# A change to a kernel

A Trainium2 kernel in Tile. Each change is traced through the code before it is run; then its result is given, and at the end why.

## The inputs

From the reference program:

~~~python
D_MODEL = 1024
BATCH = 1
SEQ = 512
DEPTH = 1
D_MIX = 1024
GDN_HEADS = 4
GDN_HEAD_DIM = 128
GDN_WIDTH = 512
GDN_CONV = 4
GDN_CHUNK = 64
DSA_HEADS = 4
DSA_HEAD_DIM = 64
DSA_WIDTH = 256
DSA_Q_RANK = 256
DSA_KV_RANK = 128
IDX_HEADS = 4
IDX_DIM = 64
DSA_TOPK_MAX = 256
Q_BLOCK = 128
CONV_CH = 256
CONV_WIDTH = 31
MEM_LEN = 256
XA_HEADS = 4
XA_HEAD_DIM = 128
XA_WIDTH = 512
D_FF = 4 * D_MODEL
EPS = 1e-6
IN_SPLITS = (3 * GDN_WIDTH, GDN_WIDTH, GDN_HEADS, GDN_HEADS,
             DSA_Q_RANK, DSA_KV_RANK, IDX_DIM, IDX_HEADS, 2 * CONV_CH)
N_IN = 3 * GDN_WIDTH + GDN_WIDTH + 2 * GDN_HEADS + DSA_Q_RANK + DSA_KV_RANK + IDX_DIM + IDX_HEADS + 2 * CONV_CH
CHUNK = 64
CONV_WIDTH_2 = D_MODEL
CONV_GROUPS = 16
CONV_K = 3
LRU_WIDTH = D_MODEL
LRU_HEADS = 16
LRU_HEAD_DIM = LRU_WIDTH // LRU_HEADS
LRU_CONV_K = 4
LRU_C = 8.0
D_FF_2 = ((-(-8 * D_MODEL // 3)) + 255) // 256 * 256
RMS_EPS = 1e-6
IN_TOTAL = sum(IN_WIDTHS)
_drawn_inputs = setup_inputs
def setup_inputs(seed=0):
    out = dict(first_inputs(seed))
    for name, value in second_inputs(seed + 1).items():
        if name != "x":
            out[name + "_2"] = value
    return out
def setup_inputs(seed=0):
    import zlib
    import numpy as np
    out = dict(_drawn_inputs(seed))
    spreads = {}
    factors = {'norm_mix': 2.742,
     'gdn_norm': 5.854,
     'dsa_q_norm': 8.0,
     'dsa_k_norm': 8.0,
     'conv_dw_b': 3.782,
     'conv_ln_g': 7.198,
     'conv_ln_b': 6.812,
     'norm_mem': 8.0,
     'norm_cross': 8.0,
     'xa_q_norm': 8.0,
     'xa_k_norm': 8.0,
     'norm_mlp': 2.82,
     'ln1_g_2': 3.825,
     'conv_b_b_2': 12.574,
     'lru_ba_2': 64.0,
     'lru_bx_2': 49.001,
     'gate_bias_2': 8.0,
     'ln2_g_2': 21.993}
    for name, (base, spread) in spreads.items():
        noise = np.random.default_rng([zlib.crc32(name.encode()), seed]).standard_normal(out[name].shape)
        drawn = base * np.exp(spread * noise) if base else spread * noise
        out[name] = __import__('jax').numpy.asarray(drawn.astype(out[name].dtype))
    for name, factor in factors.items():
        out[name] = (out[name] * factor).astype(out[name].dtype)
    return out
~~~

## The kernel

This version passes the check below. Parts that the changes do not touch are left out, as marked.

~~~python
import numpy as np
import concourse.bass as bass
import concourse.tile as tile
from concourse import mybir
F32 = mybir.dt.float32
F32R = mybir.dt.float32r
I32 = mybir.dt.int32
AF = mybir.ActivationFunctionType
ALU = mybir.AluOpType
AX = mybir.AxisListType
P = 128
T = 512
NB = T // P
KD = 8
M = 256
EPS = 1e-6
H = 4
NEG = -1.0e30
LOW = -1.0e38
GONE = -3.0e38
VEC = {}
_nv = 0
for _n, _w in (("norm_mix", 8), ("norm_mem", 8), ("norm_cross", 8), ("norm_mlp", 8), ("ln1", 8), ("ln2", 8),
               ("final", 8), ("gconv", 48), ("gnorm", 1), ("alog", 4), ("dtb", 4), ("dqn", 1), ("dkn", 1),
               ("cdw", 62), ("cdb", 2), ("clg", 2), ("clb", 2), ("xqn", 1), ("xkn", 1), ("ca", 24), ("cb", 32),
               ("cbb", 8), ("lba", 8), ("lbx", 8), ("lam", 8), ("gba", 8), ("gbb", 8)):
    VEC[_n] = (_nv, _w)
    _nv += _w
NVEC = _nv
C_ID, C_ONE, C_UP, C_GM, C_CB, C_CS, C_SEL = 0, 128, 256, 384, 512, 640, 768
C_HALF = 896
NCST = 898
FF2 = 2816
NSLOT = 77
NMM, NGT = 3, 5
def consts():
    c = np.zeros((P, NCST), np.float32)
    i = np.arange(P)
    c[:, C_ID:C_ID + P] = np.eye(P)
    c[:, C_ONE:C_ONE + P] = 1.0
    up = i[:, None] <= i[None, :]
    c[:, C_UP:C_UP + P] = up
    c[:, C_GM:C_GM + P] = np.where(up, -NEG, NEG)
    low = i[None, :] <= i[:, None]
    c[:, C_CB:C_CB + P] = np.where(low, 0.0, NEG)
    c[:, C_CS:C_CS + P] = np.where(low, 3.0e38, LOW)
    c[:64, C_HALF] = 1.0
    c[64:, C_HALF + 1] = 1.0
    c[:64, C_SEL:C_SEL + 64] = np.eye(64)
    c[:64, C_SEL + 64:C_SEL + 128] = np.eye(64)
    m = np.zeros((P, 8, P), np.int32)
    for l in range(7):
        b = i >> l
        m[:, l] = (b[:, None] % 2 == 1) & (b[None, :] == b[:, None] - 1)
    m[:, 7] = m[:, 0].T
    return c, m
def pack_w(w, cols):
    k, n = w.shape
    return np.ascontiguousarray(w.reshape(k // P, P, n // cols, cols // P, P).transpose(2, 1, 3, 0, 4)) \
        .reshape(n // cols, P, -1)
def pack_k(w, cols):
    k, n = w.shape
    return np.ascontiguousarray(w.reshape(k // P, P, n // cols, cols).transpose(2, 1, 0, 3)).reshape(n // cols, P, -1)
def lay_out(inp):
    g = {k: np.asarray(v) for k, v in inp.items()}
    f = np.float32
    a = {}
    def act(x):
        return np.ascontiguousarray(x.T.reshape(KD, P, -1).transpose(1, 0, 2))
    a["x"] = act(g["x"][0])
    a["mem"] = act(g["mem"][0])
# ... lines 72 to 89 left out
    w = g["w_in_2"][0]
    b_a, c_a, x_a, x_b, g_b, ga, gb = [w[:, i * 1024:(i + 1) * 1024] for i in range(7)]
    cx = np.concatenate([c_a.reshape(1024, 8, 1, P), x_a.reshape(1024, 8, 1, P)], axis=2).reshape(1024, 2048)
    a["w_in2"] = pack_w(np.concatenate([x_b, g_b, gb, cx, b_a, ga], axis=1), 256)
    for n in ("w_out_a_2", "w_out_b_2", "w_o_2"):
        a[n] = pack_w(g[n][0], 256)
# ... lines 96 to 108 left out
    def put(name, arr):
        o, n = VEC[name]
        v[:, o:o + n] = arr
# ... lines 112 to 121 left out
    put("cdw", g["conv_dw"][0].reshape(31, 2, P).transpose(2, 1, 0).reshape(P, 62))
    put("ca", g["conv_a_w_2"][0].reshape(3, 8, P).transpose(2, 1, 0).reshape(P, 24))
    put("cb", g["conv_b_w_2"][0].reshape(4, 8, P).transpose(2, 1, 0).reshape(P, 32))
    put("alog", np.broadcast_to(g["gdn_a_log"][0], (P, 4)))
# ... lines 126 to 129 left out
    a["cst"], a["msk"] = consts()
    return a
class Net:
    def __init__(self, nc, tc, aps):
        self.nc, self.tc, self.a = nc, tc, aps
        self.n = 0
    def t(self, pool, tag, shape=(P, T), dt=F32, bufs=None):
        self.n += 1
        kw = {} if bufs is None else {"bufs": bufs}
        return pool.tile(list(shape), dt, name=f"{tag}_{self.n}", tag=tag, **kw)
    def slot(self, tag, w=T, dt=F32):
        self.n += 1
        return self.slots.tile([P, T], dt, name=f"{tag}_{self.n}", tag="slot", bufs=NSLOT)[:, :w]
    def ps(self, tag="gt"):
        self.n += 1
        return self.psum.tile([P, T], F32, name=f"{tag}_{self.n}", tag=tag, bufs={"mm": NMM, "gt": NGT}[tag])
    def sm(self, tag, n, bufs=2):
        return self.t(self.small, tag, (P, n), F32, bufs)
    def vec(self, name, j=0, n=1):
        o = VEC[name][0] + j
        return self.vecs[:, o:o + n]
    def cst_(self, off, n=P):
        return self.cst[:, off:off + n]
    def split(self, src, scale=None, tag="hl", w=T):
        nc = self.nc
        hi, lo = self.slot(tag + "h", w, F32R), self.slot(tag + "l", w, F32R)
        if scale is None:
            nc.scalar.copy(hi, src)
            nc.vector.tensor_sub(lo, src, hi.bitcast(F32))
        else:
            nc.scalar.mul(hi, src, scale)
            nc.vector.scalar_tensor_tensor(lo, src, scale, hi.bitcast(F32), op0=ALU.mult, op1=ALU.subtract)
        return hi, lo
    def weight(self, src, size):
        nc = self.nc
        st = self.t(self.wp, "ws", (P, 2048), bufs=2)[:, :size]
        nc.sync.dma_start(st, src)
        r = []
        cut = -(-size // (2 * P)) * P
        for j in range(2):
            s = st[:, j * cut:min(size, (j + 1) * cut)]
            hi = self.t(self.wp, "wh", (P, 1024), F32R, bufs=2)[:, :s.shape[1]]
            lo = self.t(self.wp, "wl", (P, 1024), F32R, bufs=2)[:, :s.shape[1]]
            nc.scalar.copy(hi, s)
            nc.vector.tensor_sub(lo, s, hi.bitcast(F32))
            r.append((hi, lo))
        return r
    def mm3(self, ps, wh, wl, xh, xl, start, stop):
        mm = self.nc.tensor.matmul
        mm(ps, wh, xh, start=start, stop=False)
        mm(ps, wh, xl, start=False, stop=False)
        mm(ps, wl, xh, start=False, stop=stop)
    def linear(self, src, kt, cols, xs, evac, order=None):
        nt = cols // P
        order = order or range(kt)
        for c in range(src.shape[0]):
            w = self.weight(src[c], kt * cols)
            for j in range(nt):
                ps = self.ps("mm")
                for n, k in enumerate(order):
                    g, o = divmod((j * kt + k) * P, -(-kt * cols // (2 * P)) * P)
                    wh, wl = w[g]
                    s = slice(o, o + P)
                    self.mm3(ps, wh[:, s], wl[:, s], xs[k][0], xs[k][1], n == 0, n == kt - 1)
                evac(c * nt + j, ps)
    def rsqrt(self, x, scale, eps, w):
        nc = self.nc
        t = self.sm("rs_t", 32, 3)[:, :w]
        y = self.sm("rs_y", 32, 6)[:, :w]
        b = self.sm("rs_b", 32, 3)[:, :w]
        nc.vector.tensor_scalar(t, x, scale, eps, op0=ALU.mult, op1=ALU.add)
        nc.vector.tensor_scalar(y.bitcast(I32), t.bitcast(I32), -0.5, float(0x5f3759df), op0=ALU.mult, op1=ALU.add)
        nc.vector.tensor_scalar(t, t, -0.5, None, op0=ALU.mult)
        for _ in range(3):
            nc.vector.tensor_mul(b, y, y)
            nc.vector.tensor_mul(b, b, t)
            nc.vector.scalar_tensor_tensor(y, b, 1.5, y, op0=ALU.add, op1=ALU.mult)
        return y
    def bcast(self, cols, ps):
        for b, c in enumerate(cols):
            self.nc.tensor.matmul(ps[:, b * P:(b + 1) * P], c.to_broadcast([P, P]), self.cst_(C_ID),
                                  start=True, stop=True)
    def tokens(self, sq, ps, nb=NB):
        for b in range(nb):
            self.nc.tensor.matmul(ps[:, b:b + 1], sq[:, b * P:(b + 1) * P], self.cst_(C_ONE, 1),
                                  start=True, stop=True)
    def flip(self, ps, x, nb=NB):
        for b in range(nb):
            s = slice(b * P, (b + 1) * P)
            self.nc.tensor.transpose(ps[:, s], x[:, s], self.cst_(C_ID))
    def row_sums(self, ps, nb, out):
        for b in range(nb):
            s = self.t(self.small, "rsq", (P, P), F32, 2)
            self.nc.scalar.activation(s, ps[:, b * P:(b + 1) * P], AF.Square, accum_out=out[:, b:b + 1])
    def rms_start(self):
        self.acc = None
    def rms_add(self, x, w=T, eng=None):
        nc = self.nc
        s = self.slot("sq", w)
        nc.scalar.activation(s, x, AF.Square)
        if self.acc is None:
            self.acc = s
        else:
            (eng or nc.gpsimd).tensor_add(s, self.acc, s)
            self.acc = s
    def rms(self, n=T):
        ps = self.ps()
        self.tokens(self.acc, ps, n // P)
        return self.rsqrt(ps[:, :n // P], 1.0 / 1024, EPS, n // P)
    def rms_bc(self, n=T):
        y = self.rms(n)
        ps = self.ps()
        self.bcast([y[:, b:b + 1] for b in range(n // P)], ps)
        r = self.slot("rstd", n)
        self.nc.scalar.copy(r, ps[:, :n])
        return y, r
    def finish(self, i, gain):
        if i == 0:
            self.rms_start()
            self.xg = [None] * KD
        if gain is not None:
            self.xg[i] = self.split(self.x[i], self.vec(gain, i), tag="xg")
        self.rms_add(self.x[i], eng=self.nc.vector if i == KD - 1 else None)
    def build(self, out):
        tc = self.tc
        with tc.tile_pool(name="cpool", bufs=1) as self.cp, tc.tile_pool(name="wpool", bufs=2) as self.wp, \
                tc.tile_pool(name="slots", bufs=1) as self.slots, tc.tile_pool(name="small", bufs=2) as self.small, \
                tc.tile_pool(name="psum", bufs=1, space=bass.MemoryType.PSUM) as self.psum:
            self.first()
            self.second(out)
    def load_x(self):
        x = []
        for k in range(KD):
            t = self.slot("x")
            self.nc.scalar.dma_start(t, self.a["x"][:, k, :])
            x.append(t)
        return x
    def first(self):
        nc, tc = self.nc, self.tc
# ... lines 269 to 280 left out
        for k in range(KD):
            self.rms_add(x[k], eng=nc.vector)
        _, rstd = self.rms_bc()
        xn = []
        for k in range(KD):
            n = self.slot("xn")
            nc.vector.scalar_tensor_tensor(n, x[k], self.vec("norm_mix", k), rstd, op0=ALU.mult, op1=ALU.mult)
            xn.append(self.split(n, tag="xn"))
        y = self.mix(xn)
        with tc.issue_after(self.late.ins):
            self.x = self.load_x()
        def add_x(i, ps):
            nc.vector.tensor_add(self.x[i], ps, self.x[i])
            self.finish(i, "norm_cross")
        self.linear(self.a["w_out"], KD, 256, y, add_x, order=(6, 7, 4, 5, 0, 1, 2, 3))
        self.cross()
        self.mlp()
    def memory(self, mem):
        nc = self.nc
        mm = nc.tensor.matmul
        mg = []
        self.rms_start()
        for k in range(KD):
            if k % 2 == 0:
                hi, lo = self.slot("mgh", T, F32R), self.slot("mgl", T, F32R)
            s = slice(k % 2 * M, k % 2 * M + M)
            g = self.vec("norm_mem", k)
            nc.scalar.mul(hi[:, s], mem[k], g)
            nc.vector.scalar_tensor_tensor(lo[:, s], mem[k], g, hi[:, s].bitcast(F32), op0=ALU.mult, op1=ALU.subtract)
            mg.append((hi[:, s], lo[:, s]))
        for k in range(KD):
            self.rms_add(mem[k], M)
        rm = self.t(self.cp, "rm", (P, 2), F32, 1)
        nc.vector.tensor_copy(rm, self.rms(M))
        gg = self.t(self.cp, "xgg", (P, 1), F32, 1)
        nc.vector.tensor_mul(gg, self.vec("xqn"), self.vec("xkn"))
        raw = [self.slot(f"kr{j}") for j in range(2)]
        self.vx = [self.slot(f"vx{j}") for j in range(2)]
        ss = self.t(self.cp, "kss", (P, 8), F32, 1)
        def proj(src, evac):
            for c in range(2):
                w = self.weight(src[c], KD * 256)
                for j in range(2):
                    ps = self.ps("mm")
                    s = slice(j * P, (j + 1) * P)
                    for k in range(KD):
                        wh, wl = w[k // 4]
                        cs = slice(k % 4 * 256, (k % 4 + 1) * 256)
                        mm(ps[:, :M], mg[k][0][:, s], wh[:, cs], start=k == 0, stop=False)
                        mm(ps[:, :M], mg[k][0][:, s], wl[:, cs], start=False, stop=False)
                        mm(ps[:, :M], mg[k][1][:, s], wh[:, cs], start=False, stop=k == KD - 1)
                    evac(c, j, ps)
        def k_evac(c, j, ps):
            nc.scalar.mul(raw[j][:, c * 256:(c + 1) * 256], ps[:, :256], rm[:, j:j + 1])
            self.row_sums(raw[j][:, c * 256:(c + 1) * 256], 2, ss[:, j * 4 + 2 * c:j * 4 + 2 * c + 2])
        def v_evac(c, j, ps):
            nc.scalar.mul(self.vx[j][:, c * 256:(c + 1) * 256], ps[:, :256], rm[:, j:j + 1])
        proj(self.a["wk"], k_evac)
        proj(self.a["wv"], v_evac)
        r = self.rsqrt(ss, 1.0 / P, EPS, 8)
        for j in range(2):
            for h in range(H):
                s = slice(h * P, (h + 1) * P)
                nc.vector.tensor_scalar(raw[j][:, s], raw[j][:, s], r[:, j * 4 + h:j * 4 + h + 1], None, op0=ALU.mult)
        self.kx = [self.slot(f"kx{i}") for i in range(2)]
        for h in range(H):
            ps = self.ps()
            for j in range(2):
                nc.tensor.transpose(ps[:, j * P:(j + 1) * P], raw[j][:, h * P:(h + 1) * P], self.cst_(C_ID))
            nc.scalar.mul(self.kx[h // 2][:, h % 2 * M:h % 2 * M + M], ps[:, :M], gg)
    def mix(self, xn):
        nc, tc = self.nc, self.tc
        with tc.tile_pool(name="gdn", bufs=1) as self.gp:
            y = [None] * 8
            self.msk = self.t(self.gp, "msk", (P, 8, P), I32, 1)
            nc.scalar.dma_start(self.msk, self.a["msk"])
            idn = self.cst_(C_ID)[:, None, :].to_broadcast([P, NB, P])
            self.B = []
            for l in range(8):
                self.B.append(self.slot("B"))
                nc.gpsimd.tensor_copy(self.B[l].rearrange("p (b i) -> p b i", b=NB), idn)
            self.cq = []
            th = []
            qkv = {}
            self.cpad = []
            def evac(i, ps):
                if i == 0:
                    self.kab = self.slot("kab")
                    nc.scalar.copy(self.kab, ps)
                    self.gates()
                elif i < 4:
                    c = self.slot("cq")
                    nc.scalar.copy(c, ps)
                    self.cq.append(c)
                    if i == 3:
                        self.dsa_proj()
                        self.dsa_scores()
                elif 8 <= i < 10:
                    t = self.slot("th")
                    nc.scalar.activation(t, ps, AF.Tanh, scale=0.5)
                    th.append(t)
                elif 10 <= i < 12:
                    j = i - 10
                    pad = self.t(self.gp, f"cpad{j}", (P, T + 30), F32, 1)
                    nc.gpsimd.memset(pad[:, 0:30], 0.0)
                    nc.vector.scalar_tensor_tensor(pad[:, 30:], th[j], 1.0, ps, op0=ALU.add, op1=ALU.mult)
                    self.cpad.append(pad)
                    if j == 1:
                        self.conv_taps(0)
                else:
                    h, s = divmod(i - 4 if i < 8 else i - 8, 4)
                    if s < 3:
                        qkv[h, s] = self.gdn_conv(h, s, ps)
                        if s == 2:
                            qkv[h] = self.gdn_solve(h, qkv[h, 0], qkv[h, 1], qkv[h, 2])
                    else:
                        z = self.slot("z")
                        self.late = nc.scalar.activation(z, ps, AF.Silu)
                        y[h] = self.gdn_scan(h, z, qkv[h])
                        if h < 3:
                            self.dsa_select(h + 1)
                        if h == 1:
                            self.conv_taps(1)
                        if h == 2:
                            y[6], y[7] = self.conv_norm()
            self.linear(self.a["w_in"], KD, 256, xn, evac)
            y[4], y[5] = self.dsa_attend()
            return [self.split(t, tag="y") for t in y]
    def gates(self):
        nc = self.nc
        ps = self.ps()
# ... lines 412 to 414 left out
        tk = ps[:, :256].rearrange("p (b c) -> p b c", b=NB)
        sp = lambda tag, n=16: self.t(self.gp, tag, (P, n), F32, 1)
        ab = sp("ab", 48)
        abv = ab.rearrange("p (b c) -> p b c", b=NB)
# ... lines 419 to 433 left out
        nc.scalar.activation(v3(eb), abv[:, :, 4:8], AF.Exp, scale=-1.0)
        l = self.log1p(e, 16, self.gp)
        nc.vector.tensor_scalar(a, a, 0.0, None, op0=ALU.max)
        nc.vector.tensor_add(a, a, l)
# ... lines 438 to 454 left out
        nc.scalar.activation(self.el, ps2[:, 16:32], AF.Exp)
    def log1p(self, e, n, pool):
        nc = self.nc
        w, d, l, z = (self.t(pool, f"l1_{c}", (P, n), F32, 1) for c in "wdlz")
# ... lines 459 to 469 left out
    def taps(self, out, pad, w, k, bias):
        nc = self.nc
        nc.vector.tensor_scalar(out, pad[:, 0:T], w[:, 0:1], bias, op0=ALU.mult, op1=ALU.add)
        for j in range(1, k):
            nc.vector.scalar_tensor_tensor(out, pad[:, j:j + T], w[:, j:j + 1], out, op0=ALU.mult, op1=ALU.add)
    def short_conv(self, out, x, w, k, bias=0.0):
        nc = self.nc
        nc.scalar.activation(out, x, AF.Identity, scale=w[:, k - 1:k], bias=bias)
        for d in range(1, k):
            nc.vector.scalar_tensor_tensor(out[:, d:], x[:, :T - d], w[:, k - 1 - d:k - d], out[:, d:],
                                           op0=ALU.mult, op1=ALU.add)
    def gdn_conv(self, h, s, ps):
        c = self.slot("qkv")
        self.short_conv(c, ps, self.vec("gconv", (s * 4 + h) * 4, 4), 4)
        self.nc.scalar.activation(c, c, AF.Silu)
        return c
    def gdn_solve(self, h, q, k, v):
        nc = self.nc
        mm = nc.tensor.matmul
# ... lines 489 to 505 left out
        kbe, kdc, vb = self.slot("kbe"), self.slot("kdc"), self.slot("vb")
# ... lines 507 to 516 left out
        gam, qe = self.slot("gam"), self.slot("qe")
# ... lines 518 to 521 left out
        nc.scalar.activation(qe, db, AF.Exp)
        nc.vector.tensor_mul(qe, qe, q)
        kq = self.ps()
        for b in range(NB):
            mm(kq[:, sl[b]], k[:, sl[b]], q[:, sl[b]], start=True, stop=True)
        kk = self.ps()
        for b in range(NB):
            mm(kk[:, sl[b]], k[:, sl[b]], k[:, sl[b]], start=True, stop=True)
        qk = self.slot("qk")
        for b in range(NB):
            nc.vector.scalar_tensor_tensor(qk[:, sl[b]], kq[:, sl[b]], rk[:, b:b + 1], gam[:, sl[b]],
                                           op0=ALU.mult, op1=ALU.mult)
        cb = self.ps()
        self.bcast([c1[:, b:b + 1] for b in range(NB)], cb)
        nc.vector.tensor_mul(gam, gam, cb)
        at = self.slot("at")
        for b in range(NB):
            nc.vector.scalar_tensor_tensor(at[:, sl[b]], kk[:, sl[b]], rk[:, b:b + 1], gam[:, sl[b]],
                                           op0=ALU.mult, op1=ALU.mult)
        v4 = lambda t: t.rearrange("p (b i) -> p b i", b=NB)
        mk = lambda l: self.msk[:, l:l + 1, :].to_broadcast([P, NB, P])
        E, D = self.B[7], None
        nc.vector.copy_predicated(v4(E), mk(7), v4(at))
        for l in range(7):
            pp = self.ps()
            for b in range(NB):
                mm(pp[:, sl[b]], at[:, sl[b]], self.cst_(C_ID) if l == 0 else D[:, sl[b]], start=True, stop=True)
            B = self.B[l]
            nc.vector.copy_predicated(v4(B), mk(l), v4(pp))
            if l == 0:
                D = B
                continue
            if l < 6:
# ... lines 555 to 557 left out
                D = self.slot("D")
# ... lines 559 to 562 left out
            E = self.slot("E")
            nc.vector.tensor_copy(E, pe)
        pw = self.ps()
        for b in range(NB):
            mm(pw[:, sl[b]], kbe[:, sl[b]], E[:, sl[b]], start=True, stop=True)
        wt = self.slot("wt")
        nc.scalar.copy(wt, pw)
        return rq, qe, qk, kdc, vb, E, wt
    def gdn_scan(self, h, z, parts):
        nc = self.nc
        mm = nc.tensor.matmul
        rq, qe, qk, kdc, vb, E, wt = parts
        col = lambda t, b: t[:, b * 4 + h:b * 4 + h + 1]
        u, o = self.ps(), self.ps()
        vn, sums = self.slot("vn"), self.sm("oss", 4)
        S = None
        for b in range(NB):
            s = slice(b * P, (b + 1) * P)
            mm(u[:, s], E[:, s], vb[:, s], start=True, stop=b == 0)
            if b:
                mm(u[:, s], wt[:, s], S, start=False, stop=True)
            nc.vector.tensor_copy(vn[:, s], u[:, s])
            if b < NB - 1:
                ps = self.ps()
                mm(ps[:, 0:P], kdc[:, s], vn[:, s], start=True, stop=True)
            if b:
                mm(o[:, s], qe[:, s], S, start=True, stop=False)
            mm(o[:, s], qk[:, s], vn[:, s], start=b == 0, stop=True)
            if b < NB - 1:
                S2 = self.t(self.gp, "S", (P, P), F32, 4)
                if b:
                    nc.vector.scalar_tensor_tensor(S2, S, col(self.el, b), ps[:, 0:P], op0=ALU.mult, op1=ALU.add)
                else:
                    nc.vector.tensor_copy(S2, ps[:, 0:P])
                S = S2
# ... lines 598 to 602 left out
        nc.vector.tensor_mul(r, r, rq)
        on = self.slot("on")
        for b in range(NB):
            s = slice(b * P, (b + 1) * P)
            nc.scalar.mul(on[:, s], o[:, s], r[:, b:b + 1])
        ps = self.ps()
        self.flip(ps, on)
        y = self.slot("y")
        nc.vector.scalar_tensor_tensor(y, ps, self.vec("gnorm"), z, op0=ALU.mult, op1=ALU.mult)
        return y
    def conv_taps(self, j):
        nc = self.nc
        if j == 0:
            self.hw = self.t(self.gp, "cdwh", (P, 62), F32, 1)
            nc.vector.tensor_scalar(self.hw, self.vec("cdw", 0, 62), 0.5, None, op0=ALU.mult)
            self.cvo = []
        o = self.slot("cvo")
        self.taps(o, self.cpad[j], self.hw[:, 31 * j:31 * j + 31], 31, self.vec("cdb", j))
        self.cvo.append(o)
    def conv_norm(self):
        nc = self.nc
        y = [self.slot("y") for _ in range(2)]
        for e in range(2):
            ps = self.ps()
            for b in range(2):
                for j in range(2):
                    t = (2 * e + b) * P
                    nc.tensor.transpose(ps[:, (2 * b + j) * P:(2 * b + j + 1) * P], self.cvo[j][:, t:t + P],
                                        self.cst_(C_ID))
            n = self.slot("cn")
            for b in range(2):
                st, mv = self.sm("bst", 6), self.sm("bmv", 2)
                c = slice(2 * b * P, 2 * (b + 1) * P)
                nc.vector.bn_stats(st, ps[:, c])
                nc.vector.bn_aggr(mv, st)
                r = self.rsqrt(mv[:, 1:2], 1.0, EPS, 1)
                nc.vector.tensor_scalar(n[:, c], ps[:, c], mv[:, 0:1], r, op0=ALU.subtract, op1=ALU.mult)
            pt = self.ps()
            for j in range(2):
                for b in range(2):
                    nc.tensor.transpose(pt[:, (2 * j + b) * P:(2 * j + b + 1) * P],
                                        n[:, (2 * b + j) * P:(2 * b + j + 1) * P], self.cst_(C_ID))
            for j in range(2):
                nc.scalar.activation(y[j][:, 2 * e * P:2 * (e + 1) * P], pt[:, 2 * j * P:2 * (j + 1) * P], AF.Silu,
                                     scale=self.vec("clg", j), bias=self.vec("clb", j))
        return y
    def dsa_proj(self):
        nc = self.nc
        W = {}
        for n, w in (("w_qb", 512), ("w_qi", 512), ("w_kvb", 192)):
# ... lines 653 to 655 left out
        mm = nc.tensor.matmul
        self.qd, self.qi = [], []
        ss = self.t(self.gp, "dss", (P, 20), F32, 1)
        for n, dst in (("w_qi", self.qi), ("w_qb", self.qd)):
            for j in range(2):
                ps = self.ps("mm")
# ... lines 662 to 666 left out
        ps = self.ps("mm")
        mm(ps, self.cst[0:64, C_SEL:C_SEL + P], self.kab[0:64, :], start=True, stop=True)
        self.ki = self.slot("kidx")
        nc.scalar.copy(self.ki, ps)
        self.kdn = self.slot("kdn")
        pk = self.ps("mm")
        mm(pk, W["w_kvb"][:, 0:P], ckv, start=True, stop=True)
        nc.scalar.copy(self.kdn, pk)
        sq = [self.slot("dsq") for _ in range(3)]
        for j in range(2):
            nc.scalar.activation(sq[j], self.qd[j], AF.Square)
        nc.scalar.activation(sq[2], self.kdn, AF.Square)
        pt = self.ps()
        for b in range(NB):
            t = slice(b * P, (b + 1) * P)
            for j in range(2):
                c = b * 4 + 2 * j
                mm(pt[:, c:c + 2], sq[j][:, t], self.cst_(C_HALF, 2), start=True, stop=True)
            mm(pt[:, 16 + b:17 + b], sq[2][:, t], self.cst_(C_HALF, 1), start=True, stop=True)
        r = self.rsqrt(pt[:, 0:20], 1.0 / 64, EPS, 20)
        self.rqd = self.t(self.gp, "rqd", (P, 16), F32, 1)
        nc.vector.tensor_scalar(self.rqd, r[:, 0:16], 0.125, None, op0=ALU.mult)
        bc = self.ps()
        self.bcast([r[:, 16 + b:17 + b] for b in range(NB)], bc)
        gg = self.t(self.gp, "dgg", (P, 1), F32, 1)
        nc.vector.tensor_mul(gg, self.vec("dqn"), self.vec("dkn"))
        nc.vector.scalar_tensor_tensor(self.kdn, self.kdn, gg, bc, op0=ALU.mult, op1=ALU.mult)
        pv = self.ps()
        for b in range(NB):
            mm(pv[:, b * 64:(b + 1) * 64], ckv[:, b * P:(b + 1) * P], W["w_kvb"][:, P:P + 64],
               start=True, stop=True)
        self.vd = self.slot("vd", 256)
        nc.scalar.copy(self.vd, pv[:, 0:256])
    def dsa_scores(self):
        nc = self.nc
        self.bias = {}
        for b in range(1, NB):
            n = (b + 1) * P
            t = slice(b * P, (b + 1) * P)
            sc = self.slot("sc", n)
            for h in range(H):
                e = slice(64 * (h % 2), 64 * (h % 2) + 64)
                ps = self.ps()
                nc.tensor.matmul(ps[:, :n], self.qi[h // 2][e, t], self.ki[e, 0:n], start=True, stop=True)
                r = self.slot("rl", n)
                nc.scalar.activation(r, ps[:, :n], AF.Relu)
                w = self.widx[:, b * 4 + h:b * 4 + h + 1]
                if h == 0:
                    nc.vector.tensor_scalar(sc, r, w, None, op0=ALU.mult)
                else:
                    nc.vector.scalar_tensor_tensor(sc, r, w, sc, op0=ALU.mult, op1=ALU.add)
            nc.vector.tensor_tensor(sc[:, b * P:], sc[:, b * P:], self.cst_(C_CS), op=ALU.min)
            self.bias[b] = sc
    def dsa_select(self, b):
        nc = self.nc
        sc = self.bias[b]
        for _ in range(16):
            m8 = self.sm("m8", 8, 3)
            nc.vector.max(m8, sc)
            nc.vector.match_replace(sc, m8, sc, GONE)
        nc.vector.tensor_scalar(sc, sc, -2.0e38, NEG, op0=ALU.is_gt, op1=ALU.mult)
    def dsa_attend(self):
        nc = self.nc
        mm = nc.tensor.matmul
        yt = [self.slot("y") for _ in range(2)]
        for b in range(NB):
            n = (b + 1) * P
            t = slice(b * P, (b + 1) * P)
            po = self.ps()
            for h in range(H):
                e = slice(64 * (h % 2), 64 * (h % 2) + 64)
                c = b * 4 + h
                ps = self.ps()
                mm(ps[:, :n], self.qd[h // 2][e, t], self.kdn[e, 0:n], start=True, stop=True)
                lg = self.slot("lg", n)
                mx, nb, sm = self.sm("mx", 1, 6), self.sm("nb", 1, 6), self.sm("sm", 1, 6)
                bias = self.cst_(C_CB) if b == 0 else self.bias[b]
                nc.vector.tensor_tensor_reduce(lg, ps[:, :n], bias, 1.0, GONE, ALU.add, ALU.max, mx)
                nc.vector.scalar_tensor_tensor(nb, mx, -1.0, self.rqd[:, c:c + 1], op0=ALU.mult, op1=ALU.mult)
                nc.scalar.activation(lg, lg, AF.Exp, bias=nb, scale=self.rqd[:, c:c + 1], accum_out=sm)
                nc.vector.reciprocal(sm, sm)
                nc.vector.tensor_scalar(lg, lg, sm, None, op0=ALU.mult)
                pt = self.ps()
                self.flip(pt, lg, b + 1)
                pr = self.slot("pr", n)
                nc.scalar.copy(pr, pt[:, :n])
                for j in range(b + 1):
                    mm(po[e, (h // 2) * P:(h // 2 + 1) * P], self.vd[:, j * 64:(j + 1) * 64],
                       pr[:, j * P:(j + 1) * P], start=j == 0, stop=j == b)
            for j in range(2):
                nc.scalar.copy(yt[j][:, t], po[:, j * P:(j + 1) * P])
        return yt
    def cross(self):
        nc = self.nc
        mm = nc.tensor.matmul
        rs = self.sm("rsx", 4)
        nc.vector.tensor_copy(rs, self.rms())
        rs2 = self.sm("rsx2", 4)
        nc.vector.tensor_mul(rs2, rs, rs)
        qx, fx = [], []
        def q_evac(i, ps):
            q = self.slot("qx")
            nc.scalar.copy(q, ps)
            pt = self.ps()
            self.flip(pt, q)
            f, o = self.sm("gf", 4), self.sm("fx", 4, 4)
            self.row_sums(pt, NB, f)
            nc.vector.tensor_mul(f, rs2, f)
            r = self.rsqrt(f, 1.0 / P, EPS, 4)
            nc.vector.scalar_tensor_tensor(o, r, P ** -0.5, rs, op0=ALU.mult, op1=ALU.mult)
            qx.append(q)
            fx.append(o)
        self.linear(self.a["wq"], KD, 256, self.xg, q_evac)
        yx = []
        for h in range(H):
            kx = self.kx[h // 2][:, h % 2 * M:h % 2 * M + M]
            pr = [self.slot("px") for _ in range(2)]
            for b in range(NB):
                ps = self.ps()
                mm(ps[:, :M], qx[h][:, b * P:(b + 1) * P], kx, start=True, stop=True)
                mx, nb, sm = self.sm("mx", 1, 6), self.sm("nb", 1, 6), self.sm("sm", 1, 6)
                nc.vector.reduce_max(mx, ps[:, :M], axis=AX.X)
                nc.vector.scalar_tensor_tensor(nb, mx, -1.0, fx[h][:, b:b + 1], op0=ALU.mult, op1=ALU.mult)
                lg = self.slot("lg", M)
                nc.scalar.activation(lg, ps[:, :M], AF.Exp, bias=nb, scale=fx[h][:, b:b + 1], accum_out=sm)
                nc.vector.reciprocal(sm, sm)
                nc.vector.tensor_scalar(lg, lg, sm, None, op0=ALU.mult)
                pt = self.ps()
                self.flip(pt, lg, 2)
                for j in range(2):
                    (nc.scalar.copy if j else nc.vector.tensor_copy)(pr[j][:, b * P:(b + 1) * P],
                                                                     pt[:, j * P:(j + 1) * P])
            po = self.ps()
            for j in range(2):
                mm(po, self.vx[j][:, h * P:(h + 1) * P], pr[j], start=j == 0, stop=j == 1)
            yx.append(self.split(po, tag="yx"))
        def add_x(i, ps):
            nc.vector.tensor_add(self.x[i], ps, self.x[i])
            self.finish(i, "norm_mlp")
        self.linear(self.a["wo"], 4, 512, yx, add_x)
    def mlp(self):
        nc = self.nc
        _, rstd = self.rms_bc()
        nc.vector.tensor_mul(rstd, rstd, rstd)
        xg = self.xg
        for part in range(4):
            hid = []
            def up(i, ps):
                r = self.slot("tmp")
                self.late = nc.scalar.activation(r, ps, AF.Relu)
                nc.vector.tensor_mul(r, r, r)
                hid.append(self.split(r, tag="hid"))
            def down(i, ps):
                d = self.slot("tmp")
                nc.vector.tensor_mul(d, ps, rstd)
                (nc.vector if part == 3 else nc.gpsimd).tensor_add(self.x[i], self.x[i], d)
                if part == 3:
                    self.finish(i, "ln1")
            self.linear(self.a["w1"][4 * part:4 * part + 4], KD, 256, xg, up)
            self.linear(self.a["w2"][4 * part:4 * part + 4], 8, 256, hid, down)
    def second(self, out):
        nc, tc = self.nc, self.tc
        xg = self.xg
        _, rstd = self.rms_bc()
        with tc.tile_pool(name="b2", bufs=1) as bp:
            c4 = self.t(bp, "c4", (P, 8), F32, 1)
            c4n = self.t(bp, "c4n", (P, 8), F32, 1)
            hb = self.t(bp, "hb", (P, 16), F32, 1)
            nm = self.t(bp, "nlam", (P, 8), F32, 1)
            em = self.t(bp, "elam", (P, 8), F32, 1)
            lam = self.vec("lam", 0, 8)
            nc.vector.tensor_scalar(nm, lam, -1.0, None, op0=ALU.mult)
            nc.vector.tensor_tensor(em, nm, lam, op=ALU.max)
            nc.scalar.activation(em, em, AF.Exp, scale=-1.0)
            l = self.log1p(em, 8, bp)
            nc.vector.tensor_scalar(nm, nm, 0.0, None, op0=ALU.max)
            nc.vector.tensor_add(l, l, nm)
            nc.vector.tensor_scalar(c4, l, -4.0, None, op0=ALU.mult)
            nc.vector.tensor_scalar(c4n, l, 4.0, None, op0=ALU.mult)
            nc.vector.tensor_scalar(hb, self.vec("lba", 0, 16), 0.5, None, op0=ALU.mult)
            hgb = self.t(bp, "hgb", (P, 16), F32, 1)
            nc.vector.tensor_scalar(hgb, self.vec("gba", 0, 16), 0.5, None, op0=ALU.mult)
            LW = {}
            for n in ("lwa", "lwx"):
                for e in range(2):
                    LW[n, e] = self.slot(n)
                    with tc.issue_after(self.late.ins):
                        nc.scalar.dma_start(LW[n, e], self.a[n][:, 4 * e:4 * e + 4, :].rearrange("p j c -> p (j c)"))
            hs, ya, yb, mg = [None] * 8, [None] * 8, [None] * 8, [None] * 8
            hold, gates = {}, {}
            last = {}
            def lru(j, ps):
                x = self.slot("xb")
                nc.vector.tensor_mul(x, ps, rstd)
                u = self.slot("lu")
                self.short_conv(u, x, self.vec("cb", 4 * j, 4), 4, bias=self.vec("cbb", j))
                pr, pi = self.ps(), self.ps()
                nc.tensor.matmul(pr, LW["lwa", j // 4][:, j % 4 * P:(j % 4 + 1) * P], u, start=True, stop=True)
                nc.tensor.matmul(pi, LW["lwx", j // 4][:, j % 4 * P:(j % 4 + 1) * P], u, start=True, stop=True)
                tr, ti = self.slot("tr"), self.slot("ti")
                nc.scalar.activation(tr, pr, AF.Tanh, scale=0.5, bias=hb[:, j:j + 1])
                nc.scalar.activation(ti, pi, AF.Tanh, scale=0.5, bias=hb[:, 8 + j:9 + j])
                a = self.slot("la")
                nc.scalar.activation(a, tr, AF.Exp, scale=c4[:, j:j + 1], bias=c4[:, j:j + 1])
                last["act"] = nc.scalar.activation(tr, tr, AF.Tanh, scale=c4n[:, j:j + 1], bias=c4n[:, j:j + 1])
                nc.vector.scalar_tensor_tensor(u, ti, 1.0, u, op0=ALU.add, op1=ALU.mult)
                nc.scalar.activation(ti, a, AF.Square)
                nc.vector.scalar_tensor_tensor(tr, ti, 1.0, tr, op0=ALU.add, op1=ALU.mult)
                hs[j] = (a, tr, u)
            def lru2():
                with tc.issue_after(last["act"].ins):
                    for j in range(8):
                        a, th, u = hs[j]
                        last["act2"] = nc.scalar.activation(th, th, AF.Sqrt, scale=0.25)
                        nc.vector.tensor_mul(u, u, th)
                        nc.vector.tensor_tensor_scan(th, a, u, 0.0, op0=ALU.mult, op1=ALU.add)
                        hs[j] = th
            def gate(i, g, j, ps):
                o = self.slot("gate")
                nc.vector.tensor_mul(o, ps, rstd)
                nc.scalar.activation(o, o, AF.Tanh, scale=0.5, bias=hgb[:, 8 * g + j:8 * g + j + 1])
                gates[g, j] = o
            def evac_b(i, ps):
                g, j = divmod(i, 8)
                if g == 0:
                    lru(j, ps)
                    if j == 7:
                        lru2()
                elif g == 1:
                    t = self.slot("tmp")
                    nc.vector.tensor_mul(t, ps, rstd)
                    with tc.issue_after(last["act2"].ins):
                        nc.scalar.activation(t, t, AF.Gelu_apprx_tanh)
                    nc.vector.tensor_mul(t, t, hs[j])
                    yb[j] = self.split(t, tag="yb")
                elif g == 2:
                    gate(i, 1, j, ps)
                else:
                    j, s = divmod(i - 24, 2)
                    t = self.slot("tmp")
                    nc.vector.tensor_mul(t, ps, rstd)
                    if s == 0:
                        hold["c"] = t
                        return
                    nc.vector.tensor_mul(t, t, hold["c"])
                    o = self.slot("ca")
                    self.short_conv(o, t, self.vec("ca", 3 * j, 3), 3)
                    hs[j] = o
            def evac_a(i, ps):
                g, j = divmod(i, 8)
                if g == 0:
                    t = self.slot("tmp")
                    nc.vector.tensor_mul(t, ps, rstd)
                    nc.vector.tensor_mul(t, t, hs[j])
                    ya[j] = self.split(t, tag="ya")
                else:
                    gate(i, 0, j, ps)
            def out_b(i, ps):
                g = gates[1, i]
                nc.vector.scalar_tensor_tensor(g, g, 1.0, ps, op0=ALU.add, op1=ALU.mult)
            def out_a(i, ps):
                g = gates[0, i]
                nc.vector.scalar_tensor_tensor(g, g, 1.0, ps, op0=ALU.add, op1=ALU.mult)
                nc.vector.tensor_add(g, g, gates[1, i])
                mg[i] = self.split(g, tag="mg")
            self.linear(self.a["w_in2"][:20], KD, 256, xg, evac_b)
            self.linear(self.a["w_out_b_2"], KD, 256, yb, out_b)
            self.linear(self.a["w_in2"][20:], KD, 256, xg, evac_a)
            self.linear(self.a["w_out_a_2"], KD, 256, ya, out_a)
        def add_half(i, ps):
            nc.vector.scalar_tensor_tensor(self.x[i], ps, 0.5, self.x[i], op0=ALU.mult, op1=ALU.add)
            self.finish(i, "ln2")
        self.linear(self.a["w_o_2"], KD, 256, mg, add_half)
        xg = self.xg
        _, rstd = self.rms_bc()
        for half in range(2):
            hid = []
            st = {}
            def up(i, ps):
                if i % 2 == 0:
                    st["s"] = self.slot("sg")
                    nc.vector.tensor_mul(st["s"], ps, rstd)
                    nc.scalar.activation(st["s"], st["s"], AF.Silu)
                else:
                    u = self.slot("tmp")
                    nc.vector.tensor_mul(u, ps, st["s"])
                    hid.append(self.split(u, tag="fh"))
            def down(i, ps):
                d = self.slot("tmp")
                nc.vector.tensor_mul(d, ps, rstd)
                (nc.vector if half else nc.gpsimd).tensor_add(self.x[i], self.x[i], d)
                if half:
                    self.finish(i, None)
            self.linear(self.a["wgu"][11 * half:11 * half + 11], KD, 256, xg, up)
            self.linear(self.a["wd"][8 * half:8 * half + 8], 11, P, hid, down)
        _, rstd = self.rms_bc()
        for k in range(KD):
            o = self.slot("out")
            nc.vector.scalar_tensor_tensor(o, self.x[k], self.vec("final", k), rstd, op0=ALU.mult, op1=ALU.mult)
            nc.sync.dma_start(out[:, k, :], o)
def kernel(**inputs):
    import concourse.bacc as bacc
    from concourse.bass_utils import run_bass_kernel_spmd
    arrays = lay_out(inputs)
    nc = bacc.Bacc("TRN2", target_bir_lowering=False, num_devices=1)
    aps = {n: nc.dram_tensor(f"in_{n}", v.shape, mybir.dt.from_np(v.dtype), kind="ExternalInput").ap()
           for n, v in arrays.items()}
    out = nc.dram_tensor("out_0", (P, KD, T), F32, kind="ExternalOutput").ap()
    with tile.TileContext(nc) as tc:
        Net(nc, tc, aps).build(out)
    r = run_bass_kernel_spmd(nc, [{f"in_{n}": v for n, v in arrays.items()}], core_ids=[0])
    y = r.results[0]["out_0"]
    return np.ascontiguousarray(y.transpose(2, 1, 0).reshape(1, T, KD * P))
~~~

## The check

Each version is built for the chip and then run in the instruction-level simulator with its race detector on. The run must end, and the outputs must be finite and agree with the reference within bounds. A version can fail by a data race, a semaphore race, a deadlock, NaN or inf, wrong values, a read of memory that it has not written, or a refusal by the build. The simulator fills memory that was never written with NaN and refuses most reads of bytes that still belong to an earlier tile. Tile gives a tile its slot at its first write; tiles of one tag take their slots in the order in which the code first writes them, while other ready work may be reordered; a deadlock over slots is found when the kernel is built. The race detector takes semaphore waits and drains, with what follows from them, as order. Queue order serves between TensorE's matmuls and transposes, except in the row-tile case below; on another engine it does not order a compute instruction's write after an earlier compute instruction's read, whatever the distance. It also counts as data races, when nothing orders them, two engines on one PSUM bank and 32-partition quadrant, reads included; two matmuls from different row tiles of one tiling mode into one bank and quadrant; and two Pool instructions in which different Q7 cores both read or both write the same 16 partitions, the cores being counted from each operand's start partition. A wait on an engine's compute instruction covers its earlier compute instructions. Most reads of SBUF or PSUM bytes last written under another tensor's name are refused, padding included.

## Change 1, to the kernel above

~~~diff
--- before.py
+++ after.py
@@ -1,3 +1,4 @@
+from contextlib import contextmanager
 import numpy as np
 import concourse.bass as bass
 import concourse.tile as tile
@@ -31,8 +32,12 @@
 C_HALF = 896
 NCST = 898
 FF2 = 2816
-NSLOT = 77
-NMM, NGT = 3, 5
+NSLOT = 45
+BANKS = {"mm": 3, "gt": 3, "ga": 2}
+STORE = {n: g for g, names in (
+    ("io", "qkv z"), ("gdn", "kbe kdc vb gam qe qk at D E wt vn on"), ("att", "rl lg pr px"),
+    ("bb", "B"), ("hid", "hidh hidl fhh fhl"), ("tmp", "tmp sg out"), ("two", "ybh ybl yah yal ca"),
+    ("lru", "xb lu tr ti la")) for n in names.split()}
 def consts():
     c = np.zeros((P, NCST), np.float32)
     i = np.arange(P)
@@ -139,10 +144,17 @@
         return pool.tile(list(shape), dt, name=f"{tag}_{self.n}", tag=tag, **kw)
     def slot(self, tag, w=T, dt=F32):
         self.n += 1
-        return self.slots.tile([P, T], dt, name=f"{tag}_{self.n}", tag="slot", bufs=NSLOT)[:, :w]
+        store = STORE.get(tag, "slot")
+        pool, n = (self.slots, NSLOT) if store == "slot" else (self.part, self.rows[store])
+        return pool.tile([P, T], dt, name=f"{tag}_{self.n}", tag=store, bufs=n)[:, :w]
+    @contextmanager
+    def stores(self, **rows):
+        with self.tc.tile_pool(name="part", bufs=1) as self.part:
+            self.rows = rows
+            yield
     def ps(self, tag="gt"):
         self.n += 1
-        return self.psum.tile([P, T], F32, name=f"{tag}_{self.n}", tag=tag, bufs={"mm": NMM, "gt": NGT}[tag])
+        return self.psum.tile([P, T], F32, name=f"{tag}_{self.n}", tag=tag, bufs=BANKS[tag])
     def sm(self, tag, n, bufs=2):
         return self.t(self.small, tag, (P, n), F32, bufs)
     def vec(self, name, j=0, n=1):
@@ -293,8 +305,10 @@
             nc.vector.tensor_add(self.x[i], ps, self.x[i])
             self.finish(i, "norm_cross")
         self.linear(self.a["w_out"], KD, 256, y, add_x, order=(6, 7, 4, 5, 0, 1, 2, 3))
-        self.cross()
-        self.mlp()
+        with self.stores(att=8):
+            self.cross()
+        with self.stores(hid=20, tmp=4):
+            self.mlp()
     def memory(self, mem):
         nc = self.nc
         mm = nc.tensor.matmul
@@ -350,7 +364,7 @@
             nc.scalar.mul(self.kx[h // 2][:, h % 2 * M:h % 2 * M + M], ps[:, :M], gg)
     def mix(self, xn):
         nc, tc = self.nc, self.tc
-        with tc.tile_pool(name="gdn", bufs=1) as self.gp:
+        with tc.tile_pool(name="gdn", bufs=1) as self.gp, self.stores(io=6, gdn=13, att=4, bb=8):
             y = [None] * 8
             self.msk = self.t(self.gp, "msk", (P, 8, P), I32, 1)
             nc.scalar.dma_start(self.msk, self.a["msk"])
@@ -623,7 +637,7 @@
         nc = self.nc
         y = [self.slot("y") for _ in range(2)]
         for e in range(2):
-            ps = self.ps()
+            ps = self.ps("ga")
             for b in range(2):
                 for j in range(2):
                     t = (2 * e + b) * P
@@ -637,7 +651,7 @@
                 nc.vector.bn_aggr(mv, st)
                 r = self.rsqrt(mv[:, 1:2], 1.0, EPS, 1)
                 nc.vector.tensor_scalar(n[:, c], ps[:, c], mv[:, 0:1], r, op0=ALU.subtract, op1=ALU.mult)
-            pt = self.ps()
+            pt = self.ps("ga")
             for j in range(2):
                 for b in range(2):
                     nc.tensor.transpose(pt[:, (2 * j + b) * P:(2 * j + b + 1) * P],
@@ -676,7 +690,7 @@
         for j in range(2):
             nc.scalar.activation(sq[j], self.qd[j], AF.Square)
         nc.scalar.activation(sq[2], self.kdn, AF.Square)
-        pt = self.ps()
+        pt = self.ps("ga")
         for b in range(NB):
             t = slice(b * P, (b + 1) * P)
             for j in range(2):
@@ -686,12 +700,12 @@
         r = self.rsqrt(pt[:, 0:20], 1.0 / 64, EPS, 20)
         self.rqd = self.t(self.gp, "rqd", (P, 16), F32, 1)
         nc.vector.tensor_scalar(self.rqd, r[:, 0:16], 0.125, None, op0=ALU.mult)
-        bc = self.ps()
+        bc = self.ps("ga")
         self.bcast([r[:, 16 + b:17 + b] for b in range(NB)], bc)
         gg = self.t(self.gp, "dgg", (P, 1), F32, 1)
         nc.vector.tensor_mul(gg, self.vec("dqn"), self.vec("dkn"))
         nc.vector.scalar_tensor_tensor(self.kdn, self.kdn, gg, bc, op0=ALU.mult, op1=ALU.mult)
-        pv = self.ps()
+        pv = self.ps("ga")
         for b in range(NB):
             mm(pv[:, b * 64:(b + 1) * 64], ckv[:, b * P:(b + 1) * P], W["w_kvb"][:, P:P + 64],
                start=True, stop=True)
@@ -706,7 +720,7 @@
             sc = self.slot("sc", n)
             for h in range(H):
                 e = slice(64 * (h % 2), 64 * (h % 2) + 64)
-                ps = self.ps()
+                ps = self.ps("ga")
                 nc.tensor.matmul(ps[:, :n], self.qi[h // 2][e, t], self.ki[e, 0:n], start=True, stop=True)
                 r = self.slot("rl", n)
                 nc.scalar.activation(r, ps[:, :n], AF.Relu)
@@ -732,11 +746,11 @@
         for b in range(NB):
             n = (b + 1) * P
             t = slice(b * P, (b + 1) * P)
-            po = self.ps()
+            po = self.ps("ga")
             for h in range(H):
                 e = slice(64 * (h % 2), 64 * (h % 2) + 64)
                 c = b * 4 + h
-                ps = self.ps()
+                ps = self.ps("ga")
                 mm(ps[:, :n], self.qd[h // 2][e, t], self.kdn[e, 0:n], start=True, stop=True)
                 lg = self.slot("lg", n)
                 mx, nb, sm = self.sm("mx", 1, 6), self.sm("nb", 1, 6), self.sm("sm", 1, 6)
@@ -746,7 +760,7 @@
                 nc.scalar.activation(lg, lg, AF.Exp, bias=nb, scale=self.rqd[:, c:c + 1], accum_out=sm)
                 nc.vector.reciprocal(sm, sm)
                 nc.vector.tensor_scalar(lg, lg, sm, None, op0=ALU.mult)
-                pt = self.ps()
+                pt = self.ps("ga")
                 self.flip(pt, lg, b + 1)
                 pr = self.slot("pr", n)
                 nc.scalar.copy(pr, pt[:, :n])
@@ -828,7 +842,7 @@
         nc, tc = self.nc, self.tc
         xg = self.xg
         _, rstd = self.rms_bc()
-        with tc.tile_pool(name="b2", bufs=1) as bp:
+        with tc.tile_pool(name="b2", bufs=1) as bp, self.stores(two=24, lru=4, tmp=3):
             c4 = self.t(bp, "c4", (P, 8), F32, 1)
             c4n = self.t(bp, "c4n", (P, 8), F32, 1)
             hb = self.t(bp, "hb", (P, 16), F32, 1)
@@ -939,6 +953,10 @@
         self.linear(self.a["w_o_2"], KD, 256, mg, add_half)
         xg = self.xg
         _, rstd = self.rms_bc()
+        with self.stores(hid=24, tmp=5):
+            self.ffn(xg, rstd, out)
+    def ffn(self, xg, rstd, out):
+        nc = self.nc
         for half in range(2):
             hid = []
             st = {}
~~~

### Trace

1. The hunks in order.
- Import of `contextmanager`.
- Constants: `NSLOT` goes from 77 to 45. `BANKS` gives mm 3, gt 3, ga 2. `STORE` maps slot names to tags.
- `slot`: a mapped name goes to `self.part`, with `self.rows[store]` buffers. An unmapped name stays on tag "slot" with 45.
- `stores`: opens a pool "part" and sets `self.rows`.
- `ps`: buffer counts come from `BANKS`.
- `first`: `cross` runs under att=8, `mlp` under hid=20, tmp=4.
- `mix`: io=6, gdn=13, att=4, bb=8.
- `conv_norm`, `dsa_proj`, `dsa_scores`, `dsa_attend`: PSUM tiles move from "gt" to "ga".
- `second`: two=24, lru=4, tmp=3. The feed-forward part moves into `ffn` under hid=24, tmp=5.

2. Space. Each row is 512 fp32, which is 2048 bytes per partition. Rows open together: mix 45+6+13+4+8 = 76; cross 45+8 = 53; mlp 45+24 = 69; second 45+24+4+3 = 76; ffn 45+29 = 74. All are below the former 77 rows, so SBUF does not grow. PSUM is 3+3+2 = 8 tiles of 2 KiB, equal to the 8 banks the Trainium skill gives in its PSUM page. Space closes.

3. Are all mapped names used only where their store is open? `qkv`, `z`, `kbe` and `B` are used in mix; `rl`, `lg` and `pr` in mix; `px` and `lg` in cross (att open in both). The split tags "hid" and "fh" give `hidh`, `hidl`, `fhh`, `fhl`, used in mlp and ffn. `tmp` is used in mlp, second and ffn; `sg` and `out` in ffn. `ybh`, `yah` and `ca` are in second. Each has its key in `rows`. Parts of `first` and `gdn_solve` are left out and are not guessed at.

4. The "ga" banks in `dsa_attend`: `po` lives over four heads and holds one bank; `ps` then `pt` take the other in turn. Does `pt` need `ps` free? `ps` is last read by `tensor_tensor_reduce(lg, ps...)`, and `flip(pt, lg, b + 1)` comes after that through `lg`. The next head's `ps` waits on `nc.scalar.copy(pr, pt[:, :n])`. The bank of `po` frees after the two copies to `yt`. No cycle. `dsa_proj` takes `pt`, `bc`, `pv`, each read out before a third is needed; `conv_norm` holds `ps` and `pt` once each per `e`. This closes.

5. "gt" with 3: `gdn_scan` holds `u` and `o`, and the state `ps` takes the third. In trip b=0 that `ps` is read by `tensor_copy(S2, ...)`; b=1 reuses it after that. The final `ps` for `flip(ps, on)` follows the last state read. In `lru`, `pr` and `pi` are two tiles. In `cross`, `po` is used with no other tile open, and the per-block `ps` and `pt` are read before. This closes on the printed lines.

6. gdn=13: in `gdn_solve`, `kbe kdc vb gam qe qk at` are 7, an old and a new `D` and `E` make at most 11, and `wt` comes once D is finished. `gdn_scan` then holds `kdc vb qe qk E wt vn on`, which is 8. io=6: three qkv, then z, 4. att=4: `lg` and `pr` in attend come in pairs, `rl` one at a time. bb=8: eight `B`, written once each. cross att=8: two `px` and one `lg` per block. These close.

7. hid=20 in mlp: one part holds 8 pairs = 16 rows; the next part's pairs take the 4 spare rows, and the rest wait for `down`, whose reads precede on TensorE in code order. tmp=4: `r` and `d` are short-lived. In ffn, 11 pairs = 22 of 24; `sg` and `tmp` hold two, and `out` needs one at a time. These close.

8. Tag "slot" at 45 in `second`: x 8, xg 16, `rstd` 1, `LW` 4, then gates[1] 8 = 37. Later gates[0] brings it to 41 with LW free, and `mg` arrives once xg has been read. This fits. two=24: at g==1, 8 pairs of yb = 16; `ca` adds 8 = 24. `ya` pairs come in g==0 of `evac_a`, after `w_out_b_2` read yb. This fits.

9. lru=4: which of `xb lu tr ti la` outlive one call? The call ends with `hs[j] = (a, tr, u)`. These are an `la`, a `tr` and an `lu` tile, all on tag "lru". Their next accesses are in `lru2`, called only `if j == 7`.
Trip j=0: xb0 takes row 1, lu0 row 2; `short_conv(u, x, ...)` is xb0's last reader, so row 1 frees. tr0 takes row 3, ti0 row 4, and la0 row 1. After `scalar_tensor_tensor(tr, ti, 1.0, tr, ...)` ti0 frees row 4. Rows held: lu0, tr0, la0.
Trip j=1: xb1 takes row 4 through `nc.vector.tensor_mul(x, ps, rstd)`. lu1 has its first write in `nc.scalar.activation(out, x, AF.Identity, ...)` inside `short_conv`. Rows held: lu0, tr0, la0, xb1, all four. xb1 frees only after that same `short_conv` has read it, so it cannot supply lu1.

10. Can lu0, tr0 or la0 free early by reordering? lu0 is read by `nc.vector.tensor_mul(u, u, th)` and la0 by `tensor_tensor_scan(th, a, u, ...)`, both after the `Sqrt` on `th`. That `Sqrt` stands under `issue_after(last["act"].ins)`, and `last["act"]` is the Tanh of j=7, which needs tr7, hence lu7 and everything before it. tr0 as `hs[0]` is even read in g==1 by `tensor_mul(t, t, hs[j])`. So lu1 waits for a release of lu0, tr0 or la0, and each of those waits for j=7, which comes after lu1. The cycle is closed on every schedule.
By demand: 8 trips keep 3 tiles each, 24 rows, against 4. The 24 rows of "two" cannot help, since these names map to "lru".

11. Was this demand served before? Yes: with one tag of 77, x 8 + xg 16 + rstd + LW 4 + 24 held = 53 rows, plus transients. The new split removes that sharing, so the disagreement is real.

12. Weighing. Spaces, banks, names and the other stores close on the printed lines. The "lru" store has a certain slot cycle at the second trip of `lru`, independent of data and schedule. A deadlock over slots is found while the kernel is built, ahead of any simulated value or race. The forecast is that the build stops with a deadlock on tag "lru".

Verdict before the run: it deadlocks (chance of passing: 2 in 100).

### Result

The version deadlocked.

~~~text
DeadlockException: Deadlock detected!
Tile lu_1561_7106 (needed by I-7107, InstActivation from kernel.py::491) is waiting for a slot of tag 'lru' of pool 'part' (bufs=4); all of that tag's slots are held by la_1558_7073, lu_1553_7060, tr_1556_7069, xb_1560_7104.
Tile ws_1643_7531 (needed by I-7532, InstDMACopy from kernel.py::178) is waiting for a slot of tag 'ws' of pool 'wpool' (bufs=2); all of that tag's slots are held by ws_1609_7329, ws_1630_7455.
Tile mm_1601_7283 (needed by I-7284, InstMatmult from kernel.py::191) is waiting for a slot of tag 'mm' of pool 'psum' (bufs=3); all of that tag's slots are held by mm_1572_7135, mm_1580_7181, mm_1593_7237.
Tile wh_1612_7335 (needed by I-7337, InstTensorCopy from kernel.py::185) is waiting for a slot of tag 'wh' of pool 'wpool' (bufs=2); all of that tag's slots are held by wh_1591_7233, wh_1610_7331.
If the tiles on a line above must be live at the same time, raise bufs= for their tag or give some of them another tag.
  line 993, in kernel: with tile.TileContext(nc) as tc:
~~~

## Trying a fix

Steps 9 and 10 found this fault: `lu_1561` waits for tag 'lru' (bufs=4), held by `lu_1553`, `tr_1556`, `la_1558` and `xb_1560`. The repair must supply at least 25 rows; merging "lru" with "two" reuses rows idle before `lru2` and keeps second's total at 76.

~~~diff
--- before.py
+++ after.py
@@ -37,6 +37,6 @@
 STORE = {n: g for g, names in (
     ("io", "qkv z"), ("gdn", "kbe kdc vb gam qe qk at D E wt vn on"), ("att", "rl lg pr px"),
-    ("bb", "B"), ("hid", "hidh hidl fhh fhl"), ("tmp", "tmp sg out"), ("two", "ybh ybl yah yal ca"),
-    ("lru", "xb lu tr ti la")) for n in names.split()}
+    ("bb", "B"), ("hid", "hidh hidl fhh fhl"), ("tmp", "tmp sg out"),
+    ("two", "ybh ybl yah yal ca xb lu tr ti la")) for n in names.split()}
 def consts():
     c = np.zeros((P, NCST), np.float32)
@@ -843,5 +843,5 @@
         xg = self.xg
         _, rstd = self.rms_bc()
-        with tc.tile_pool(name="b2", bufs=1) as bp, self.stores(two=24, lru=4, tmp=3):
+        with tc.tile_pool(name="b2", bufs=1) as bp, self.stores(two=28, tmp=3):
             c4 = self.t(bp, "c4", (P, 8), F32, 1)
             c4n = self.t(bp, "c4n", (P, 8), F32, 1)
~~~

Trip j=7 holds 21 older tiles plus `lu`, `tr`, `ti` and `la`: 25 of 28. Later `yb` pairs wait only for `lru2`, then 16 `yb` and 8 `ca` make 24, and `ya` waits for `w_out_b_2`, issued earlier. Space stays at 76 rows. The risk is a second shortage after `lru`, in tag "slot" at 45 or in `ffn`, which the first deadlock could hide; the counts, about 42 and 22 of 24, leave room. Chance of passing: 88 in 100.

The patched version passed the check.

The run confirms that the slot cycle is gone and that no second shortage followed; it was not made on a chip. The patch cures the fault and keeps every row count within 77. It gives up the separate "lru" store. "The repair must supply at least 25 rows" holds only while `lru2` runs at j=7; an earlier call for the first channels would lower it.

## Why change 1 failed

The deciding rule, from the terms of the check, is that a tile takes its slot at its first write and first writes of one tag keep code order; the message names the four tiles that hold the slots, and the code still has accesses to each of them. The accesses in `lru2()` are tied by `issue_after(last["act"].ins)` to the Tanh of j=7, so they cannot be moved ahead of the later trips. The store must therefore hold every tile kept until `lru2()` plus those in work. Before the change, all these names drew on one tag of 77 slots, whose idle rows served them.

On a chip. The build stops while the instructions are being ordered, so no program exists and nothing reaches a chip.

The trace in hindsight. Step 9 decided it, naming the four holders; step 10 closed the cycle. Recounted, the row totals 76, 53, 69, 76 and 74, and the 24 rows against 4, hold. The 53 rows in step 11 and the 37 in step 8 are too high: the two first-half `LW` tiles are last read at j=3 and the other two by the matmuls of j=7, which come before the first write of that trip's `la`. None is live once 24 tiles are held, which gives 49 before transients, and none by `gates[1]`, which gives 33. Neither slip changes the forecast.

Step 6 is false in "eight `B`, written once each": each is filled by `tensor_copy` and written again by `copy_predicated` in all four `gdn_solve` calls; the demand of eight rows stands. Step 6 also leans on left-out lines of `gdn_solve` and `gdn_scan`, and step 4 on some of `dsa_proj`. Step 5 is false in "This closes on the printed lines", as is the like sentence in step 12: step 5 does not count the "gt" tiles of `gdn_solve`, and lines of both functions are left out. The patched version keeps the mix and PSUM splits, so its pass settles those doubts for the simulator. It does not test step 8's claim that 24 rows suffice for `two`, since that store now has 28 and also serves the former `lru` names.

To carry over. When a shared slot tag is split into smaller ones, count for each new tag the tiles stored in Python lists or dicts until a later loop, times the trips before that loop, plus those in work. The full count is needed where the last uses are ordered after the later trips, as `issue_after` orders them here; a use that can be scheduled earlier may free its slot sooner. A tag whose names look like temporaries may hold results across every trip.
